# A change to a kernel

A Trainium2 kernel in raw Bass. Each change is traced through the code before it is run; then its result is given, and at the end why.

## The inputs

From the reference program:

~~~python
D_MODEL = 1024
BATCH = 1
SEQ = 512
DEPTH = 1
HEAD_DIM = 64
A_HEADS = 8
A_Q_RANK = 256
A_V_LATENT = 128
IDX_HEADS = 8
IDX_DIM = 64
B_HEADS = 8
D_FF = 2816
MAX_TOPK = 256
Q_BLOCK = 128
ROPE_THETA = 10000.0
EPS = 1e-6
A_WIDTH = A_HEADS * HEAD_DIM
B_WIDTH = B_HEADS * HEAD_DIM
IN_SPLITS = (A_Q_RANK, HEAD_DIM, A_V_LATENT, IDX_DIM, IDX_HEADS,
             B_WIDTH, B_WIDTH, B_WIDTH, D_MODEL, D_MODEL)
IN_COLS = sum(IN_SPLITS)
CHUNK = 64
D_MIX = D_MODEL
M_HEADS = 4
M_WIDTH = D_MIX // 2
M_HEAD_DIM = M_WIDTH // M_HEADS
CONV_WIDTH = 4
A_HEADS_2 = 4
A_WIDTH_2 = D_MIX - M_WIDTH
A_HEAD_DIM = A_WIDTH_2 // A_HEADS_2
A_QK_DIM = A_HEAD_DIM // 2
IN_SIZES = (2 * M_WIDTH, M_WIDTH, M_WIDTH, M_HEADS, M_HEADS, A_WIDTH_2, A_WIDTH_2, A_WIDTH_2)
IN_COLS_2 = sum(IN_SIZES)
IN_SPLITS_2 = tuple(int(s) for s in np.cumsum(IN_SIZES)[:-1])
N_GROUPS = 4
EXPERTS_PER_GROUP = 8
N_EXPERTS = N_GROUPS * EXPERTS_PER_GROUP
TOP_K = 2
D_EXPERT = D_MODEL // 2
def setup_inputs(seed=0):
    out = dict(first_inputs(seed))
    for name, value in second_inputs(seed + 1).items():
        if name != "x":
            out[name + "_2"] = value
    return out
def setup_inputs(seed=0):
    import zlib
    import numpy as np
    out = dict(_drawn_inputs(seed))
    spreads = {}
    factors = {'g_cq': 3.033,
     'g_q_a': 5.344,
     'g_k_a': 6.546,
     'g_ffn2': 3.176,
     'norm1_w_2': 2.833,
     'b_igate_2': 64.0,
     'conv_b_2': 37.592,
     'm_norm_w_2': 40.44,
     'q_norm_w_2': 5.538,
     'k_norm_w_2': 5.764,
     'lambda_k1_2': 64.0,
     'a_norm_w_2': 33.112,
     'b_group_2': 29.056,
     'b_expert_2': 39.336,
     'norm2_w_2': 8.0}
    for name, (base, spread) in spreads.items():
        noise = np.random.default_rng([zlib.crc32(name.encode()), seed]).standard_normal(out[name].shape)
        drawn = base * np.exp(spread * noise) if base else spread * noise
        out[name] = __import__('jax').numpy.asarray(drawn.astype(out[name].dtype))
    for name, factor in factors.items():
        out[name] = (out[name] * factor).astype(out[name].dtype)
    return out
~~~

## The kernel

This version passes the check below. Parts that the changes do not touch are left out, as marked.

~~~python
import collections
import contextlib
import functools
import itertools
import numpy as np
import concourse.bass as bass
from concourse import mybir
F32 = mybir.dt.float32
F32R = mybir.dt.float32r
I32 = mybir.dt.int32
ALU = mybir.AluOpType
ACT = mybir.ActivationFunctionType
# ... lines 13 to 37 left out
def shape_constants():
# ... lines 39 to 41 left out
    m["ident"] = r == c
# ... lines 43 to 64 left out
class Step:
    def __init__(self, kind, **what):
        self.kind = kind
        self.key = self.unit = self.bank = self.y = self.gain = None
        self.n = self.m = self.k = self.i = 0
        for name in what:
            object.__setattr__(self, name, what[name])
class Use:
    def __init__(self, t, before, at):
        self.t, self.before, self.at = t, before, at
class Ring:
    def __init__(self, tiles):
        self.slots = collections.deque([t, None, n] for n, t in enumerate(tiles))
    def take(self, until):
        t, before, at = self.slots.popleft()
# ... lines 80 to 87 left out
        before, self.until[n] = self.until[n], until
# ... lines 89 to 100 left out
    def did(self, stream, *key, by=1):
        name = stream if by == 16 else self.OWN.get(stream, self.engine)
        n = self.n[name] = self.n.get(name, 0) + by
        if not self.real:
            assert (stream,) + key not in self.at, (stream, key)
            self.at[(stream,) + key] = name, n
        assert self.at[(stream,) + key] == (name, n)
        return self.sem(name), by
    def after(self, stream, *key):
        if not self.real:
            return None, 1
        name, n = self.at[(stream,) + key]
        return self.sem(name), n
class Nothing:
    def then_inc(self, sem, by):
        return self
# ... lines 117 to 119 left out
    def wait_ge(self, sem, value):
        if self.e is not None and self.passed.get(id(sem), 0) < value:
            self.passed[id(sem)] = value
            self.e.wait_ge(sem, value)
    def matmul(self, *a, **k):
        return self.e.matmul(*a, **k) if self.e is not None else Nothing()
    def transpose(self, *a, **k):
        return self.e.transpose(*a, **k) if self.e is not None else Nothing()
    def activation(self, *a, **k):
        return self.e.activation(*a, **k) if self.e is not None else Nothing()
    def preload_act_table_set(self, *a, **k):
        return self.e.preload_act_table_set(*a, **k) if self.e is not None else Nothing()
    def tensor_tensor(self, *a, **k):
        return self.e.tensor_tensor(*a, **k) if self.e is not None else Nothing()
# ... lines 134 to 149 left out
    def memset(self, *a, **k):
        return self.e.memset(*a, **k) if self.e is not None else Nothing()
# ... lines 152 to 159 left out
def build(nc, A, out):
    with contextlib.ExitStack() as ctx:
        counts = Counts(nc, ctx)
        did, after = counts.did, counts.after
        place = [(nc.sbuf_base + 63) // 64 * 64]
        names = [0]
        def sb(shape, dt=F32, name="t"):
            names[0] += 1
            size = int(np.prod(shape[1:])) * 4
            t = nc.alloc_sbuf_tensor_at(f"{name}_{names[0]}", shape, dt, offset=place[0])
            place[0] += (size + 63) // 64 * 64
            assert place[0] <= nc.sbuf_usable_end, (name, place[0], nc.sbuf_usable_end)
            return t
        def pair(shape, name="t"):
            return sb(shape, F32R, name + "H"), sb(shape, F32R, name + "L")
        def twice(size, name):
            at = place[0]
            t = sb([128, size], F32, name)
            return t, nc.alloc_sbuf_tensor_at(name + "L", [128, size], F32R, offset=at)
# ... lines 179 to 196 left out
        rstage = nc.alloc_sbuf_tensor_at("rstage", [128, len(RMATS) * 128], F32, offset=nc.sbuf_usable_end // 64 * 64 - 16384)
        moe_top = top_end - 4096 * NMOE
        moe_low = moe_top - 4096 * NLOW
        acc = nc.alloc_sbuf_tensor_at("acc", [128, 512], F32, offset=top_end)
        xsq = [nc.alloc_sbuf_tensor_at(f"xsq{k}", [128, 512], F32, offset=top_end + 2048 + 2048 * k) for k in range(2)]
        cs, sn = [nc.alloc_sbuf_tensor_at(n, [128, 512], F32, offset=top_end - 4096 + 2048 * k) for k, n in enumerate(("cs", "sn"))]
        ang, nn = [nc.alloc_sbuf_tensor_at(n, [128, 512], F32, offset=top_end - 18432 + 2048 * k) for k, n in enumerate(("ang", "nn"))]
        posi = nc.alloc_sbuf_tensor_at("posi", [128, 512], I32, offset=top_end - 14336)
        zero = nc.alloc_sbuf_tensor_at("zero", [128, 1024], F32, offset=top_end - 22528)
# ... lines 206 to 211 left out
        def mat(name):
            return mats[:, MATS.index(name), :]
# ... lines 214 to 733 left out
        def mixer2():
# ... lines 735 to 740 left out
            M.D = sb([128, 1280], F32, "D")
            M.S = pair([128, 1280], "S")
            place[0] = at
            M.ha = ha = pair([128, 4, 512], "ha")
            tiles = rings(3, 3)
            M.mv = mv = pair([128, 4, 512], "mv")
            M.gcol, M.lam = sb([128, 4, 4], F32, "gcol"), sb([128, 4], F32, "lam")
# ... lines 748 to 757 stand in the diff
                convs[m] = dense(steps, ("conv", m), wcols("w_in_2", m * 128, 128), 8, h, ("craw", m), None, n)
            def conv_in(m):
                s = Step("conv_in", m=m, bank=convs[m], y=cv.take(("conv", m)), before=prev[0])
                prev[0] = ("cvt", m, 3)
                convs[m] = s.y
                add(s)
            def conv_split(m):
# ... lines 765 to 787 left out
            def gates_of(hd):
                b = alt[hd % 2]
                add(Step("head_gates", n=hd, bG=banks.take(("mdg", hd, 2), b[0]), bD=banks.take(("mdd", hd, 3), b[1]), bM=banks.take(("em", hd), b[2])))
# ... lines 791 to 807 left out
            def abs_of(hd):
                part("head_abs", hd, s=vals[hd], bM=head[hd].bM)
# ... lines 810 to 814 left out
            def project_if():
                P.b_if = dense(steps, ("if",), wcols("w_if", 0, 128), 8, h, ("fr", 0), "norm", 4)
# ... lines 817 to 820 left out
            def av_rows(kk):
                P.av = P.av or [banks.take(("av", tt), n) for tt, n in enumerate((3, 4, 5, 6))]
                rows_of("av", 3080, kk, P.av)
            add(Step("ones_row"))
            project_if()
            add(Step("gates_in", bank=P.b_if))
            steps.append(Step("norm", gain="norm1", bank=banks.take(("nln", "norm1"), 5)))
            conv(0, 6)
            conv(4, 7)
            conv_in(0)
# ... lines 831 to 836 stand in the diff
            conv_split(4)
            mv_rows(1)
            conv(1, 6)
            conv_in(1)
            add(Step("gates_turn", bank=banks.take(("gcol",), 4)))
            mv_rows(2)
            mv_rows(3)
# ... lines 844 to 853 left out
            part("head_exp_d", 0, bD=head[0].bD)
            part("head_em", 0, bM=head[0].bM)
            part("head_exp_g", 0, bG=head[0].bG)
# ... lines 857 to 869 left out
            part("head_exp_g", 1, bG=head[1].bG)
            part("head_r", 0, s=norms[0])
            part("head_out", 0, s=norms[0])
            part("head_exp_d", 1, bD=head[1].bD)
            scores_of(1)
            part("head_em", 1, bM=head[1].bM)
# ... lines 876 to 885 left out
            part("head_exp_d", 2, bD=head[2].bD)
            part("head_ln", 1, s=vals[1])
            conv(7, 7)
            part("head_em", 2, bM=head[2].bM)
# ... lines 890 to 896 left out
            part("head_exp_g", 2, bG=head[2].bG)
# ... lines 898 to 907 left out
            part("head_exp_d", 3, bD=head[3].bD)
            part("head_ln", 2, s=vals[2])
            part("head_em", 3, bM=head[3].bM)
            part("head_exp_g", 3, bG=head[3].bG)
# ... lines 912 to 1045 left out
            for m in range(8):
                if m == 2:
                    for n in reversed(range(NMOE + NLOW)):
                        t = [nc.alloc_sbuf_tensor_at(f"stage_moe{n}{part}", [128, 1024], dt, offset=moe_low + 4096 * n) for part, dt in (("", F32), ("L", F32R))]
# ... lines 1050 to 1059 left out
        def moe():
# ... lines 1061 to 1119 left out
            for spot in spots:
                over = [k for k, (a, b, _) in enumerate(areas) if a < spot + BIG and spot < b]
                bigs.append((max(over), spot, [areas[k][2] for k in over]))
            bigs.sort()
            large = Ring([nc.alloc_sbuf_tensor_at(f"large{k}", [128, BIG // 4], F32, offset=spot) for k, (_, spot, _) in enumerate(bigs)])
            for k, (_, _, untils) in enumerate(bigs):
# ... lines 1126 to 1155 left out
            def project(n, part):
# ... lines 1157 to 1159 left out
                s.units = [weights(source(n)(name, part), 4, 512, ("mm", "gu", n, j2, part)) for j2, name in enumerate(("w_gate_2", "w_up_2"))]
# ... lines 1161 to 1230 left out
        def pe_program(pe):
            def mm3(o, a, b, start, stop, skip=False):
                pe.matmul(o, a[0], b[0], start=start, stop=False, skip_group_check=skip)
                pe.matmul(o, a[0], b[1], start=False, stop=False, skip_group_check=skip)
                return pe.matmul(o, a[1], b[0], start=False, stop=stop, skip_group_check=skip)
# ... lines 1236 to 1242 left out
            def free(use):
                if use.before:
                    pe.wait_ge(*after(*use.before))
# ... lines 1246 to 1269 left out
            def down(s):
                free(s.bank)
                for k, (u, j) in enumerate(s.chunks):
# ... lines 1273 to 1277 left out
            def norm(s):
# ... lines 1279 to 1281 left out
                pe.matmul(s.bank.t[:, :], mat("ones"), acc[:, :], start=True, stop=True).then_inc(*did("nx", s.gain))
            def columns(s):
                pe.wait_ge(*after("nr", s.gain))
                free(s.bank)
                for tt in range(4):
                    t = pe.transpose(s.bank.t[:, 4 * tt:4 * tt + 4], rn[0:4, 128 * tt:128 * tt + 128], mat("ident")[0:4, 0:4])
# ... lines 1288 to 1299 left out
            def chunk_norm(s):
                pe.wait_ge(*after("csq", *s.key))
                free(s.bank2)
                pe.matmul(s.bank2.t[:, :], mat(s.ones), s.sq.t[:, :], start=True, stop=True).then_inc(*did("cms", *s.key))
            def chunk_turn(s):
                if s.rope:
                    pe.wait_ge(*(after("cg", *s.key) if s.gain is not None else after("cy", *s.key)))
                    free(s.bank3)
                    pe.matmul(s.bank3.t[:, :], mat("perm"), s.y.t[:, :], start=True, stop=True).then_inc(*did("cperm", *s.key))
# ... lines 1309 to 1321 left out
            def mixer1_stage(steps, M):
                for s in steps:
# ... lines 1324 to 1338 left out
                    elif s.kind == "cq_norm":
                        free(s.bank)
                        for k in range(2):
                            pe.wait_ge(*after("cqsq", k))
                            pe.matmul(s.bank.t[:, :], mat("ones"), s.sq[k].t[:, :], start=k == 0, stop=k == 1).then_inc(*did("cqms", k))
# ... lines 1344 to 1362 left out
                    elif s.kind == "turn_p":
                        for e in range(2):
                            pe.wait_ge(*after("prob", n + e))
                            free(s.banks[e])
                            for q in range(i + 1):
                                t = pe.transpose(s.banks[e].t[:, q * 128:(q + 1) * 128], s.p[e].t[:, q * 128:(q + 1) * 128], mat("ident"))
# ... lines 1369 to 1381 left out
                    elif s.kind == "b1":
                        c, po = n // 2, slice(64 * (n % 2), 64 * (n % 2) + 64)
                        pe.wait_ge(*after("qk", c, 1))
                        for j in range(4):
# ... lines 1386 to 1390 left out
                            t = pe.matmul(z.t[:, off:off + 128], rident[:, :], rmats[:, 2, :], start=False, stop=True, skip_group_check=True)
                        t.then_inc(*did("mm", "b1", n))
                    elif s.kind == "b2":
                        pe.wait_ge(*after("sp", n))
                        for j in range(4):
                            bk, off, _ = REG[j]
                            for j2 in range(j, 4):
                                o2, N = REG[j2][2], 512 - 128 * j2
                                at = off + 128 * (j2 - j)
                                for part in M.SP[n % 2]:
                                    t = pe.matmul(s.z[bk].t[:, at:at + N], rmats[:, 0, :] if j2 == j else rmats[:, 1, :], part[:, o2:o2 + N],
                                                  start=False, stop=True, skip_group_check=True)
# ... lines 1403 to 1426 left out
            def mixer2_stage(steps, M):
                for s in steps:
# ... lines 1429 to 1440 left out
                        chunk_turn(s.c)
                    elif s.kind == "barrier":
                        for e in s.events:
                            pe.wait_ge(*after(*e))
                    elif s.kind == "gates_turn":
                        pe.wait_ge(*after("ig",))
                        free(s.bank)
                        for q in range(4):
# ... lines 1449 to 1467 stand in the diff
                        for j in range(4):
                            bk, off, _ = REG[j]
                            N = 512 - 128 * j
                            free(s.zs[bk])
                            t = mm3(s.zs[bk].t[:, off:off + N], both(M.mk[k], slice(None), slice(128 * j, 128 * j + 128)),
                                    both(M.mq[k], slice(None), slice(128 * j, 512)), True, True, skip=True)
                        t.then_inc(*did("mm", "mz", n))
# ... lines 1475 to 1489 left out
                    elif s.kind == "head_norm":
                        pe.wait_ge(*after("hsq", n))
                        free(s.bank)
                        pe.matmul(s.bank.t[:, :], mat("ones"), s.sq.t[:, :], start=True, stop=True).then_inc(*did("hrms", n))
                    elif s.kind == "lam":
                        pe.wait_ge(*after("lprod",))
                        free(s.bank)
                        pe.matmul(s.bank.t[:, 0:2], mat("ones"), M.lam[:, 0:2], start=True, stop=True).then_inc(*did("mm", "lam"))
# ... lines 1498 to 1508 left out
                    elif s.kind == "turn_a":
                        pe.wait_ge(*after("dmix", n))
                        free(s.bank)
                        for q in range(n % 4 + 1):
                            t = pe.transpose(s.bank.t[:, q * 128:(q + 1) * 128], s.p.t[:, q * 128:(q + 1) * 128], mat("ident"))
# ... lines 1514 to 1522 left out
                    elif s.kind == "dfinish":
                        pe.wait_ge(*after("dsq", n))
                        free(s.bank)
                        pe.matmul(s.bank.t[:, :], mat("ones"), s.sq.t[:, :], start=True, stop=True).then_inc(*did("drms", n))
            def expert_steps(steps):
                for s in steps:
                    n = s.n
                    if s.kind == "turn_x":
# ... lines 1531 to 1533 left out
                        for k in range(8):
                            t = pe.transpose(s.bank.t[:, k * BLK:(k + 1) * BLK], rows[:, k // 4, :, k % 4], mat("ident")[0:BLK, 0:BLK])
                        t.then_inc(*did("mm", "xT", n))
                    elif s.kind == "project":
# ... lines 1538 to 1542 left out
                        for j in range(4):
                            for j2, u in enumerate(s.units):
# ... lines 1545 to 1548 left out
                    elif s.kind == "turn_hid":
# ... lines 1550 to 1552 left out
                        for j in range(4):
                            t = pe.transpose(s.bank.t[:, 128 * j:128 * j + 128], cols4[:, :, j], mat("ident"))
# ... lines 1555 to 1579 left out
            def moe_stage(steps, M):
                for s in steps:
# ... lines 1582 to 1584 left out
                    elif s.kind == "factors":
                        pe.wait_ge(*after("acc", "norm2", 7))
                        free(s.bank)
                        for tt in range(4):
                            t = pe.matmul(s.bank.t[:, tt:tt + 1], acc[:, tt * 128:(tt + 1) * 128], mat("ones")[:, 0:1], start=True, stop=True, skip_group_check=True)
                        t.then_inc(*did("mm", "factors"))
                    elif s.kind == "router":
                        pe.wait_ge(*after("lgT",))
                        free(s.bank)
                        for tt in range(4):
                            t = pe.transpose(s.bank.t[:, 36 * tt:36 * tt + 36], M.lgT[:, tt * 128:(tt + 1) * 128], mat("ident")[0:36, 0:36])
                        t.then_inc(*did("mm", "lg36"))
                    elif s.kind == "turn_xT":
                        free(s.bank)
                        for k in range(4):
                            t = pe.transpose(s.bank.t[:, k * 128:(k + 1) * 128], xT[:, 4 * q + k, n * 128:(n + 1) * 128], mat("ident"))
                        t.then_inc(*did("mm", "xt", n, q))
                    elif s.kind == "choose":
# ... lines 1603 to 1606 left out
                        pe.matmul(s.bank.t[:, 0:128], rmats[:, 5, :], a32.rearrange("p a n -> p (a n)"), start=True, stop=False, skip_group_check=True)
                        for t2 in range(3):
                            t = pe.matmul(s.bank.t[:, 32 * t2 + 32:128].rearrange("p (a n) -> p a n", n=32), rones[:, :],
                                          a32[:, t2:t2 + 1, :].broadcast_to([128, 3 - t2, 32]), start=False, stop=t2 == 2, skip_group_check=True)
# ... lines 1611 to 1614 left out
                    elif s.kind == "first":
# ... lines 1616 to 1619 left out
                        for c in range(2):
                            free(s.banks[c])
                            for k in range(4):
                                for tt in range(4):
                                    t = pe.matmul(s.banks[c].t[:, 128 * k:128 * k + 128], xt[:, tt, 512 * c:512 * c + 512].rearrange("p (m k) -> p m k", k=4)[:, :, k],
                                                  M.oh[:, 128 * tt:128 * tt + 128], start=tt == 0, stop=tt == 3, skip_group_check=True)
# ... lines 1626 to 1633 left out
                    elif s.kind == "fold":
                        pe.wait_ge(*after("bd",))
                        free(s.bank)
                        pe.matmul(s.bank.t[:, 0:36], mat("ones")[0:36, :], R["bd"][0:36, :], start=True, stop=True).then_inc(*did("mm", "br"))
# ... lines 1638 to 1657 left out
        def act_program(act):
# ... lines 1659 to 1663 left out
            def free(use):
                if use.before:
                    act.wait_ge(*after(*use.before))
            def round_weights(u):
                act.wait_ge(*after("land%d" % u.raw.at, u.i))
                free(u.high)
                act.activation(u.high.t[:, 0:u.size], u.raw.t[0][:, 0:u.size], ACT.Copy).then_inc(*did("w_hi", u.i))
# ... lines 1671 to 1690 left out
            def operand(s):
                act.wait_ge(*after(*s.ready))
                act.activation(h[0][:, s.k, :], xT[:, s.k, :], ACT.Copy, scale=col(s.gain, s.k)).then_inc(*did("hh", s.gain, s.k))
# ... lines 1694 to 1706 left out
            def chunk_copy(s):
                y, key = s.y.t, s.key
                if not s.times:
                    act.wait_ge(*after("mm", *key))
                    free(s.y)
                    act.activation(y[:, :], s.bank.t[:, :], ACT.Copy).then_inc(*did("cy", *key))
# ... lines 1713 to 1720 left out
            def chunk_turn(s):
# ... lines 1722 to 1727 left out
                act.activation(s.out[0], s.y.t[:, :], ACT.Copy, scale=s.scale).then_inc(*did("chi", *s.key))
            def split_rows(s):
# ... lines 1730 to 1732 left out
                for tt in range(4):
                    act.activation(s.out[0][:, tt, :], s.banks[tt].t[:, :], ACT.Copy, scale=rcol[:, tt, 0:1]).then_inc(*did("hi_" + name, tt))
            def ffn_stage(steps):
                for s in steps:
# ... lines 1737 to 1739 left out
                    elif s.kind == "operands":
                        act.wait_ge(*after("rstage",))
                        act.activation(rmats[:, :, :].rearrange("p a b -> p (a b)"), rstage[:, :], ACT.Copy)
                        act.activation(rident[:, :], mat("ident"), ACT.Copy)
                        act.activation(rones[:, :], mat("ones"), ACT.Copy).then_inc(*did("operands"))
# ... lines 1745 to 1754 left out
                    elif s.kind == "gated":
                        act.wait_ge(*after("hf", *key))
                        act.activation(s.hid[0][:, s.m, :], s.hf.t[:, :], ACT.Copy).then_inc(*did("hidh", *key))
# ... lines 1758 to 1769 left out
            def mixer1_stage(steps, M):
                for s in steps:
# ... lines 1772 to 1796 left out
                    elif s.kind == "cq_norm":
# ... lines 1798 to 1800 left out
                        for k in range(2):
                            act.wait_ge(*after("cqy", k))
                            act.activation(M.cq[0][:, k, :], s.y[k].t[:, :], ACT.Copy).then_inc(*did("cqh", k))
                    elif s.kind == "split_va":
                        act.wait_ge(*after("mm", "vw", 3))
                        act.wait_ge(*after("rcol", "g_mix"))
                        for tt in range(4):
                            act.activation(M.va[0][:, tt, :], s.banks[tt].t[:, 0:128], ACT.Copy, scale=rcol[:, tt, 0:1]).then_inc(*did("hi_va", tt))
                    elif s.kind == "split_wuv":
                        act.wait_ge(*after("wuv_in",))
                        act.activation(M.wuv[0][:, :, :], M.wuvF[:, :, :].rearrange("p (a b) d -> p a (b d)", b=2), ACT.Copy).then_inc(*did("hi_wuv"))
                    elif s.kind == "amask0":
                        act.activation(M.amask[:, 0:128], mat("tru"), ACT.Copy, scale=NEG).then_inc(*did("amask0"))
# ... lines 1814 to 1826 left out
                    elif s.kind == "turn_p":
                        for e in range(2):
# ... lines 1829 to 1832 left out
                            act.activation(M.PT[0][:, 0:i + 1, s.k + e, :], src, ACT.Copy).then_inc(*did("pth", n + e))
                    elif s.kind == "values":
# ... lines 1835 to 1837 left out
                        act.activation(M.ol[0][:, :], s.bank.t[:, :], ACT.Copy).then_inc(*did("olh", n))
                    elif s.kind == "expand":
                        for c2 in range(2):
                            act.wait_ge(*after("mm", "expand", n, c2))
                            for e2 in range(2):
                                pp = slice(64 * e2, 64 * e2 + 64)
                                act.activation(M.ya[0][pp, 2 * s.g + c2, i * 128:(i + 1) * 128], s.banks[c2].t[pp, 128 * e2:128 * e2 + 128],
                                               ACT.Copy).then_inc(*did("yah", n, c2, e2))
                    elif s.kind == "split_qk":
# ... lines 1847 to 1849 left out
                        act.activation((M.qb, M.kb)[s.k][0][:, :], s.y.t[:, :], ACT.Copy, scale=(0.125, 1.0)[s.k]).then_inc(*did("qkh", n, s.k))
# ... lines 1851 to 1862 left out
                    elif s.kind == "b1_split":
                        act.wait_ge(*after("bsp", n, 2))
                        act.activation(M.SPH[n % 2][:, :], M.T[n % 2][0][:, :], ACT.Copy).then_inc(*did("sph", n))
# ... lines 1866 to 1871 left out
                    elif s.kind == "b2_split":
                        act.wait_ge(*after("bexp", n, 2))
                        act.activation(M.SPH[n % 2][:, :], M.T[n % 2][0][:, :], ACT.Copy).then_inc(*did("weights_bh", n))
                    elif s.kind == "b3_split":
                        c, pp = n // 2, slice(64 * (n % 2), 64 * (n % 2) + 64)
                        act.wait_ge(*after("mm", "b3", n))
                        act.activation(M.yb[0][pp, c, :], s.bank.t[pp, :], ACT.Copy).then_inc(*did("ybh", n))
# ... lines 1879 to 1885 left out
                    elif s.kind == "split_mg":
# ... lines 1887 to 1890 left out
                        act.activation(M.mg[0][:, m, :], s.mt.t[:, :], ACT.Copy).then_inc(*did("mgh", m))
            def mixer2_stage(steps, M):
                for s in steps:
# ... lines 1894 to 1912 left out
                    elif s.kind == "barrier":
                        for e in s.events:
                            act.wait_ge(*after(*e))
                    elif s.kind == "gates_log":
                        act.wait_ge(*after("fr", 1))
                        act.activation(M.br[:, :], M.fr[:, :], ACT.Abs).then_inc(*did("brow", 0))
                        act.wait_ge(*after("brow", 0))
                        table("log_exp")
# ... lines 1921 to 1926 stand in the diff
                        act.activation(s.y.t[:, :], s.y.t[:, :], ACT.Silu).then_inc(*did("csilu", m))
                        act.wait_ge(*after("csilu", m))
                        if s.held:
                            act.wait_ge(*after(*s.held))
                        act.activation(s.out[0][:, :], s.y.t[:, :], ACT.Copy, scale=s.scale).then_inc(*did("convh", m))
                    elif s.kind == "so_log":
                        y = s.y.t
                        act.wait_ge(*after("sor", n))
# ... lines 1935 to 1938 left out
                    elif s.kind == "head_em":
                        act.wait_ge(*after("mm", "bM", n))
# ... lines 1941 to 1943 left out
                        act.activation(M.em[:, :], s.bM.t[:, :], ACT.Exp, scale=-1.0).then_inc(*did("em", n))
                    elif s.kind == "head_exp_d":
                        act.wait_ge(*after("gcol",))
                        act.wait_ge(*after("mm", "bD", n))
# ... lines 1948 to 1950 left out
                        for j in range(4):
                            o = REG[j][2]
                            act.activation(M.D[:, o:o + 128], s.bD.t[:, 128 * j:128 * j + 128], ACT.Exp, bias=M.gcol[:, j, n:n + 1], scale=-1.0).then_inc(*did("mdd", n, j))
                    elif s.kind == "head_exp_g":
                        act.wait_ge(*after("mm", "bG", n))
                        if n:
                            act.wait_ge(*after("ms", n - 1))
                        for j in range(3):
                            o, N = REG[j][2], 512 - 128 * j
                            act.activation(M.D[:, o + 128:o + N], s.bG.t[:, 128 * j + 128:512], ACT.Exp, bias=M.gcol[:, j, n:n + 1], scale=-1.0).then_inc(*did("mdg", n, j))
                    elif s.kind == "head_split":
# ... lines 1962 to 1964 left out
                        act.activation(M.S[0][:, :], M.D[:, :], ACT.Copy).then_inc(*did("msh", n))
# ... lines 1966 to 1987 left out
                    elif s.kind == "head_out":
                        act.wait_ge(*after("hg", n))
                        act.activation(M.hm[0][:, n, :], s.s.y.t[:, :], ACT.Copy).then_inc(*did("hmh", n))
# ... lines 1991 to 1994 left out
                    elif s.kind == "dlogits":
                        W = 128 * (n % 4 + 1)
                        for c, p in enumerate((s.p0, s.p1)):
# ... lines 1998 to 2001 left out
                    elif s.kind == "turn_a":
# ... lines 2003 to 2006 left out
                        act.activation(M.PT[0][:, 0:i + 1, 128 * i:128 * i + 128], s.bank.t[:, 0:128 * i + 128].rearrange("p (q n) -> p q n", n=128), ACT.Copy).then_inc(*did("dpth", n))
                    elif s.kind == "dvalues":
                        act.wait_ge(*after("mm", "dval", n))
                        free(s.y)
                        act.activation(s.y.t[:, :], s.bank.t[:, :], ACT.Copy).then_inc(*did("dy", n))
# ... lines 2012 to 2014 left out
                    elif s.kind == "dfinish":
# ... lines 2016 to 2019 left out
                        act.activation(M.ha[0][:, n, :], s.y.t[:, :], ACT.Copy, scale=1.0 - (0.8 - 0.6 * 1.0)).then_inc(*did("hah", n))
            def expert_steps(steps):
                for s in steps:
                    n = s.n
                    if s.kind == "project":
                        if s.i == 1:
# ... lines 2026 to 2029 left out
                            act.activation(M3.gu[n % 2][:, :], s.bank.t[:, :], ACT.Copy, scale=M3.rs[:, n:n + 1]).then_inc(*did("gucopy", n))
# ... lines 2031 to 2037 left out
                    elif s.kind == "down":
# ... lines 2039 to 2043 left out
                        act.activation(rows_of_block(n)[:, 0:512], s.bank.t[0:BLK, :], ACT.Copy).then_inc(*did("yo", n, 0))
                        if n == NB - 1:
                            act.wait_ge(*after("mm", "dn", n, 3, 1))
                            act.activation(rows_of_block(n)[:, 512:1024], s.bank.t[BLK:2 * BLK, :], ACT.Copy).then_inc(*did("yo", n, 1))
# ... lines 2048 to 2050 left out
            def moe_stage(steps, M):
                for s in steps:
# ... lines 2053 to 2059 left out
                    elif s.kind == "router_copy":
                        act.wait_ge(*after("mm", "router"))
                        act.activation(M.lgT[:, :], s.bank.t[0:36, :], ACT.Copy).then_inc(*did("lgT"))
                    elif s.kind == "turn_xT":
                        act.wait_ge(*after("mm", "xt", n, q))
                        act.activation(xt[:, n, 512 * q:512 * q + 512], s.bank.t[:, :], ACT.Copy).then_inc(*did("xt", n, q))
# ... lines 2066 to 2071 left out
                    elif s.kind == "first":
                        act.wait_ge(*after("gain_in", 7))
                        for c in range(2):
                            act.wait_ge(*after("mm", "first", c))
                            for k in range(4):
                                t = act.activation(M.xF2[:, :, 4 * c + k, :], s.banks[c].t[:, 128 * k:128 * k + 128].rearrange("p (e n) -> p e n", e=2),
                                                   ACT.Copy, scale=gain2[:, 4 * c + k:4 * c + k + 1])
# ... lines 2079 to 2109 left out
        def dve_program(dve):
            state = {"unit": 0, "rt": 1}
            def free(use):
                if use.before:
                    dve.wait_ge(*after(*use.before))
# ... lines 2115 to 2128 left out
            def low(L, src, H, scale=1.0):
                if scale == 1.0:
                    return dve.tensor_tensor(L, src, H.bitcast(F32), ALU.subtract)
                return dve.scalar_tensor_tensor(L, src, scale, H.bitcast(F32), ALU.mult, ALU.subtract)
# ... lines 2133 to 2160 left out
            def chunk_turn(s):
# ... lines 2162 to 2173 left out
                low(s.out[1], y[:, :], s.out[0], s.scale).then_inc(*did("c", *key))
# ... lines 2175 to 2180 left out
            def rope_tables():
# ... lines 2182 to 2194 left out
                for j, c in enumerate((c1, c2, c3)):
# ... lines 2196 to 2205 left out
            def ffn_stage(steps):
                for s in steps:
# ... lines 2208 to 2221 left out
                    elif s.kind == "gated":
# ... lines 2223 to 2229 left out
                        low(s.hid[1][:, s.m, :], s.hf.t[:, :], s.hid[0][:, s.m, :]).then_inc(*did("hid", *key))
# ... lines 2231 to 2241 left out
            def mixer1_stage(steps, M):
                for s in steps:
# ... lines 2244 to 2269 left out
                    elif s.kind == "cq_norm":
# ... lines 2271 to 2274 left out
                        for k in range(2):
                            dve.wait_ge(*after("cqh", k))
                            low(M.cq[1][:, k, :], s.y[k].t[:, :], M.cq[0][:, k, :]).then_inc(*did("cqn", k))
# ... lines 2278 to 2282 left out
                    elif s.kind == "split_wuv":
                        dve.wait_ge(*after("hi_wuv",))
                        low(M.wuv[1][:, :, :], M.wuvF[:, :, :].rearrange("p (a b) d -> p a (b d)", b=2), M.wuv[0][:, :, :]).then_inc(*did("wuv"))
# ... lines 2286 to 2294 left out
                    elif s.kind == "score":
# ... lines 2296 to 2305 left out
                        if n == 7:
                            dve.wait_ge(*after("sc", i, n))
                            dve.scalar_tensor_tensor(sc[:, i * 128:], mat("tru"), NEG, sc[:, i * 128:], ALU.mult, ALU.add).then_inc(*did("scm", i))
# ... lines 2309 to 2318 left out
                    elif s.kind == "turn_p":
                        for e in range(2):
                            src = s.banks[e].t[:, 0:128 * (i + 1)].rearrange("p (s n) -> p s n", n=128)
                            dve.wait_ge(*after("pth", n + e))
                            low(M.PT[1][:, 0:i + 1, s.k + e, :], src, M.PT[0][:, 0:i + 1, s.k + e, :]).then_inc(*did("pt", n + e))
                    elif s.kind == "values":
                        dve.wait_ge(*after("olh", n))
                        low(M.ol[1][:, :], s.bank.t[:, :], M.ol[0][:, :]).then_inc(*did("ol", n))
                    elif s.kind == "expand":
                        for c2 in range(2):
                            for e2 in range(2):
                                pp, at = slice(64 * e2, 64 * e2 + 64), slice(i * 128, (i + 1) * 128)
                                dve.wait_ge(*after("yah", n, c2, e2))
                                low(M.ya[1][pp, 2 * s.g + c2, at], s.banks[c2].t[pp, 128 * e2:128 * e2 + 128], M.ya[0][pp, 2 * s.g + c2, at]).then_inc(*did("ya", n, c2, e2))
# ... lines 2333 to 2336 left out
                    elif s.kind == "split_qk":
# ... lines 2338 to 2342 left out
                        low(t[1][:, :], s.y.t[:, :], t[0][:, :], (0.125, 1.0)[s.k]).then_inc(*did("qk", n, s.k))
# ... lines 2344 to 2348 left out
                    elif s.kind == "b1_split":
                        dve.wait_ge(*after("sph", n))
                        low(M.T[n % 2][1][:, :], M.T[n % 2][0][:, :], M.SPH[n % 2][:, :]).then_inc(*did("sp", n))
                    elif s.kind == "b2_split":
                        dve.wait_ge(*after("weights_bh", n))
                        low(M.T[n % 2][1][:, :], M.T[n % 2][0][:, :], M.SPH[n % 2][:, :]).then_inc(*did("weights_b", n))
                    elif s.kind == "b3_split":
                        c, pp = n // 2, slice(64 * (n % 2), 64 * (n % 2) + 64)
                        dve.wait_ge(*after("ybh", n))
                        low(M.yb[1][pp, c, :], s.bank.t[pp, :], M.yb[0][pp, c, :]).then_inc(*did("yb", n))
# ... lines 2359 to 2371 left out
                    elif s.kind == "split_mg":
                        dve.wait_ge(*after("mgh", m))
                        low(M.mg[1][:, m, :], s.mt.t[:, :], M.mg[0][:, m, :]).then_inc(*did("mg", m))
            def mixer2_stage(steps, M):
                for s in steps:
# ... lines 2377 to 2393 left out
                    elif s.kind == "square":
                        square(s)
                    elif s.kind == "split_rows":
                        split_rows(s)
                    elif s.kind == "barrier":
                        for e in s.events:
                            dve.wait_ge(*after(*e))
# ... lines 2401 to 2406 stand in the diff
                        dve.wait_ge(*after("nr", "norm1"))
                        dve.tensor_tensor(fr[:, :], s.bank.t[32:36, :], rn[32:36, :], ALU.mult).then_inc(*did("fr", "r"))
                        dve.tensor_tensor(ir[:, :], s.bank.t[0:4, :], rn[0:4, :], ALU.mult).then_inc(*did("fr", 0))
                        dve.wait_ge(*after("fr", "r"))
                        dve.tensor_scalar(fr[:, :], fr[:, :], col("bf")[0:4, :], None, ALU.add).then_inc(*did("fr", 1))
                        dve.wait_ge(*after("fr", 0))
                        dve.tensor_scalar(ir[:, :], ir[:, :], col("bi")[0:4, :], None, ALU.add).then_inc(*did("ir"))
                    elif s.kind == "gates_scan":
                        ir, fr, br, mr = M.ir, M.fr, M.br, M.mr
                        dve.wait_ge(*after("brow", 2))
                        dve.scalar_tensor_tensor(fr[:, :], fr[:, :], 0.0, br[:, :], ALU.min, ALU.subtract).then_inc(*did("fr", 2))
                        dve.wait_ge(*after("fr", 2))
                        dve.wait_ge(*after("ones_row",))
                        dve.tensor_tensor_scan(br[:, :], mr[:, :], fr[:, :], 0.0, ALU.mult, ALU.add).then_inc(*did("fr", 3))
                        dve.wait_ge(*after("fr", 3))
# ... lines 2422 to 2424 left out
                        dve.tensor_tensor_scan(fr[:, :], ir[:, :], ir[:, :], 0.0, ALU.max, ALU.max).then_inc(*did("gmax"))
                        dve.wait_ge(*after("gmax",))
                        dve.tensor_tensor(mr[:, :], br[:, :], fr[:, :], ALU.add).then_inc(*did("mrow"))
# ... lines 2428 to 2444 left out
                    elif s.kind == "conv_split":
                        dve.wait_ge(*after("convh", m))
                        low(s.out[1][:, :], s.y.t[:, :], s.out[0][:, :], s.scale).then_inc(*did("conv", m))
# ... lines 2448 to 2457 left out
                    elif s.kind == "head_split":
                        dve.wait_ge(*after("msh", n))
                        low(M.S[1][:, :], M.D[:, :], M.S[0][:, :]).then_inc(*did("ms", n))
# ... lines 2461 to 2479 left out
                    elif s.kind == "head_out":
                        dve.wait_ge(*after("hmh", n))
                        low(M.hm[1][:, n, :], s.s.y.t[:, :], M.hm[0][:, n, :]).then_inc(*did("hm", n))
# ... lines 2483 to 2503 left out
                    elif s.kind == "turn_a":
                        i = n % 4
                        dve.wait_ge(*after("dpth", n))
                        low(M.PT[1][:, 0:i + 1, 128 * i:128 * i + 128], s.bank.t[:, 0:128 * i + 128].rearrange("p (q n) -> p q n", n=128),
                            M.PT[0][:, 0:i + 1, 128 * i:128 * i + 128]).then_inc(*did("dpt", n))
                    elif s.kind == "dfinish":
# ... lines 2510 to 2513 left out
                        low(M.ha[1][:, n, :], y[:, :], M.ha[0][:, n, :], 1.0 - (0.8 - 0.6 * 1.0)).then_inc(*did("ha", n))
# ... lines 2515 to 2519 left out
            def wide(ap, shape, axis=2):
                return ap.unsqueeze(axis).broadcast_to(shape)
# ... lines 2522 to 2531 left out
            def choose(s, M):
# ... lines 2533 to 2544 left out
                for q, v_ in enumerate(("v1", "v2")):
# ... lines 2546 to 2584 left out
                then(dve.tensor_tensor(R["Br"].rearrange("p (q a) n -> p q a n", q=2), R["B"][:, :, :].rearrange("p (q a) n -> p q a n", q=2),
                                       rcol[:, :, 0].unsqueeze(1).unsqueeze(3).broadcast_to([128, 2, 4, K]), ALU.mult))
# ... lines 2587 to 2658 left out
                            dve.tensor_tensor(xt[:, tt, 512 * c:512 * c + 512], s.banks[i].t[:, :], xt[:, tt, 512 * c:512 * c + 512], ALU.add).then_inc(*did("add", n, i))
# ... lines 2660 to 2662 left out
            def moe_stage(steps, M):
                for s in steps:
                    if s.kind == "fold":
                        dve.tensor_scalar(R["bd"][0:36, :], mat("ident")[0:36, 0:36], col("b_r")[0:36, :], None, ALU.mult).then_inc(*did("bd"))
# ... lines 2667 to 2794 left out
        def sp_program(sp):
            def load(u, reg=None):
# ... lines 2797 to 2804 left out
                for n, (at, src) in enumerate(u.parts):
# ... lines 2806 to 2825 left out
            for i, (t, before) in enumerate(M3.yy):
# ... lines 2827 to 2922 left out
~~~

## The check

Each version is built for the chip and then run in the instruction-level simulator with its race detector on. The run must end, and the outputs must be finite and agree with the reference within bounds. A version can fail by a data race, a semaphore race, a deadlock, NaN or inf, wrong values, a read of memory that it has not written, or a refusal by the build. The simulator fills memory that was never written with NaN and refuses most reads of bytes that still belong to an earlier tile. The race detector takes semaphore waits and drains, with what follows from them, as order. Queue order serves between TensorE's matmuls and transposes, except in the row-tile case below; on another engine it does not order a compute instruction's write after an earlier compute instruction's read, whatever the distance. It also counts as data races, when nothing orders them, two engines on one PSUM bank and 32-partition quadrant, reads included; two matmuls from different row tiles of one tiling mode into one bank and quadrant; and two Pool instructions in which different Q7 cores both read or both write the same 16 partitions, the cores being counted from each operand's start partition. A wait on an engine's compute instruction covers its earlier compute instructions. Most reads of SBUF or PSUM bytes last written under another tensor's name are refused, padding included.

## Change 1, to the kernel above

~~~diff
--- before.py
+++ after.py
@@ -748,10 +748,13 @@
             M.aq, M.ak = [pair([128, 512], "aq")], [pair([128, 512], "ak")]
             mark2 = place[0]
             assert moe_top >= mark2 - 8192
+            rows_place = place[0]
             M.ir, M.fr, M.br, M.mr = [sb([4, 512], F32, "row") for _ in range(4)]
+            M.gmr = [nc.alloc_sbuf_tensor_at(f"gate_rows{k}", [128, 512], F32R, offset=rows_place + 2048 * k)[64:100, :] for k in (1, 3)]
             M.raw, cv = sb([128, 515], F32, "raw"), ring(2, [128, 512], "cv")
             M.mq, M.mk = [pair([128, 512], "mq") for _ in range(2)], [pair([128, 512], "mk") for _ in range(2)]
             sos, M.em = ring(2, [128, 512], "so"), sb([128, 512], F32, "em")
+            M.sel = sb([128, 4], F32R, "sel")
             assert place[0] <= top_end
             convs, so, prev = {}, {}, [None]
             def conv(m, n):
@@ -831,6 +834,7 @@
             factor_columns(steps, "norm1", 5)
             add(Step("gates_log"))
             add(Step("gates_scan"))
+            add(Step("gates_split"))
             mv_rows(0)
             conv_in(4)
             conv_split(0)
@@ -1449,19 +1453,20 @@
                             t = pe.transpose(s.bank.t[:, 4 * q:4 * q + 4], M.ir[:, 128 * q:128 * q + 128], mat("ident")[0:4, 0:4])
                         t.then_inc(*did("mm", "gcol"))
                     elif s.kind == "head_gates":
-                        sel = mat("ident")[0:4, n:n + 1].broadcast_to([4, 128])
-                        pe.wait_ge(*after("gmax",))
+                        sel = M.sel[64:100, n:n + 1].broadcast_to([36, 128])
+                        pe.wait_ge(*after("sel",))
+                        pe.wait_ge(*after("gmax_lo",))
                         free(s.bD)
                         pe.wait_ge(*after("operands",))
-                        pe.matmul(s.bD.t[:, :], sel, M.fr[:, :], start=True, stop=False, skip_group_check=True)
+                        pe.matmul(s.bD.t[:, :], sel, M.gmr[0][:, :], start=True, stop=False, skip_group_check=True)
                         for j in range(4):
                             t = pe.matmul(s.bD.t[:, 128 * j:128 * j + 128], rident[:, :], rpos, start=False, stop=j == 3, skip_group_check=True)
                         t.then_inc(*did("mm", "bD", n))
-                        pe.wait_ge(*after("mrow",))
+                        free(s.bG)
+                        pe.matmul(s.bG.t[:, :], sel, M.gmr[0][:, :], start=True, stop=True).then_inc(*did("mm", "bG", n))
+                        pe.wait_ge(*after("mrow_lo",))
                         free(s.bM)
-                        pe.matmul(s.bM.t[:, :], sel, M.mr[:, :], start=True, stop=True).then_inc(*did("mm", "bM", n))
-                        free(s.bG)
-                        pe.matmul(s.bG.t[:, :], sel, M.fr[:, :], start=True, stop=True).then_inc(*did("mm", "bG", n))
+                        pe.matmul(s.bM.t[:, :], sel, M.gmr[1][:, :], start=True, stop=True).then_inc(*did("mm", "bM", n))
                     elif s.kind == "head_scores":
                         k = n % 2
                         pe.wait_ge(*after("conv", 4 + n))
@@ -1921,6 +1926,11 @@
                         act.activation(M.br[:, :], M.br[:, :], ACT.Exp, scale=-1.0).then_inc(*did("brow", 1))
                         act.wait_ge(*after("brow", 1))
                         act.activation(M.br[:, :], M.br[:, :], ACT.Ln, bias=col("one")[0:4, :]).then_inc(*did("brow", 2))
+                    elif s.kind == "gates_split":
+                        act.wait_ge(*after("gmr_zero",))
+                        for k, name in enumerate(("gmax", "mrow")):
+                            act.wait_ge(*after(name))
+                            act.activation(M.gmr[k][0:4, :], (M.fr, M.mr)[k][:, :], ACT.Copy).then_inc(*did(name + "_hi"))
                     elif s.kind == "conv_split":
                         act.wait_ge(*after("cvt", m, 3))
                         table("silu")
@@ -2401,6 +2411,14 @@
                     elif s.kind == "ones_row":
                         dve.memset(M.mr[:, :], 1.0).then_inc(*did("ones_row"))
                         dve.memset(M.raw[:, 0:3], 0.0).then_inc(*did("raw_zero"))
+                        for k in range(2):
+                            t = dve.memset(M.gmr[k].bitcast(F32), 0.0)
+                        t.then_inc(*did("gmr_zero"))
+                        dve.tensor_tensor(M.sel[64:100, :], mat("ident")[64:100, 64:68], mat("ident")[64:100, 96:100], ALU.add).then_inc(*did("sel"))
+                    elif s.kind == "gates_split":
+                        for k, name in enumerate(("gmax", "mrow")):
+                            dve.wait_ge(*after(name + "_hi"))
+                            low(M.gmr[k][32:36, :], (M.fr, M.mr)[k][:, :], M.gmr[k][0:4, :]).then_inc(*did(name + "_lo"))
                     elif s.kind == "gates_in":
                         ir, fr = M.ir, M.fr
                         dve.wait_ge(*after("mm", "if"))
~~~

### Trace

1. Hunks in order.
   - Allocation: `M.gmr` is two `[128, 512]` F32R tensors laid over the second and fourth row buffers (`k in (1, 3)`) and sliced to partitions 64 to 99. `M.sel` is `[128, 4]` F32R.
   - Schedule: a `gates_split` step follows `gates_scan`.
   - PE `head_gates`: `sel` becomes 36 rows from partition 64. The moving operand becomes `M.gmr`. bG now comes before bM, and the waits become `sel`, `gmax_lo` and `mrow_lo`.
   - ACT `gates_split`: the high parts go into `M.gmr[k][0:4]`, signalled `_hi`.
   - DVE `ones_row`: two memsets and one add that forms `sel`. DVE `gates_split`: the low parts go into `M.gmr[k][32:36]`, signalled `_lo`.

2. Does the overlay collide with the rows? `M.ir, M.fr, M.br, M.mr` are `[4, 512]` F32, 2048 bytes each, a multiple of 64, starting at `rows_place`. If `place[0]` is 64-aligned, `sb` uses it directly, and it begins aligned by `// 64 * 64` and is advanced in units of 64. So `gate_rows1` has the offset of `fr` and `gate_rows3` that of `mr`. The rows use partitions 0 to 3 and the slices use 64 to 99. No byte is shared, so neither tensor overwrites the other.

3. Who first writes the 36 partitions? `dve.memset(M.gmr[k].bitcast(F32), 0.0)` covers 64 to 99 of both under the same tensor names, before any read. Rows 68 to 95 stay zero, so the matmul over 36 rows meets no unwritten memory. `sel` is written over `[64:100, :]`, all four columns. Rows 100 to 127 are never written and never read.

4. Is `sel` the right selector? `ident[64:100, 64:68]` has ones at partition 64+i, column i. `ident[64:100, 96:100]` has ones at partition 96+i, column i. Their sum for column n has ones at 64+n and 96+n, so the product is high row n plus low row n. Rows n = 0 and n = 3 both come out as intended. Both inputs of this add start at partition 64, and so does its output.

5. Is the matmul legal? Stationary and moving operands both start at partition 64 with K = 36 and both are F32R. Partition 64 is an allowed row start, and 36 rows fit in 64 to 127. In the bD bank it is followed by `rident` with K = 128, which is a different tiling mode, not another row tile of one mode. All three `sel` matmuls use the same row position.

6. Is the order sound? ACT waits `gmr_zero`, then `gmax`, writes 64 to 67 and increments `gmax_hi`. DVE waits that, subtracts and increments `gmax_lo`. PE waits `gmax_lo`, which through this chain covers the high write and the memset. For k = 1 the same runs with `mrow`, and PE waits `mrow_lo` before bM. The memset's increment sits on the second memset only; a wait on an engine's compute instruction covers its earlier compute instructions, so the first is covered too. DVE overwrites 96 to 99 after its own memset, but the `gmax_hi` wait already follows `gmr_zero` through ACT.

7. Can the waits form a circle? ACT `gates_split` needs `gmax` and `mrow`, which DVE makes in `gates_scan`, one step earlier. DVE `gates_split` then needs the two `_hi` signals, and ACT does not need `_lo` between them. ACT passes k = 0 and k = 1 without DVE's help. The bG move puts `free(s.bG)` ahead of bM; for head 0 and head 1 the printed schedule has ACT taking `head_em` before `head_exp_g`, and the semaphores of the bD, bM and bG matmuls are looked up by key. No circle shows in the printed lines. Whether later left-out lines rewrite `fr` or `mr` is not visible.

8. Are the engine operands of `gates_split` legal? ACT has one tensor input, `M.fr` at partition 0, and an output at partition 64. Moving an input between 32-aligned starts has a precedent in form, on DVE: `fr[:, :]` at 0 is written from `s.bank.t[32:36, :]` and `rn[32:36, :]`. This one stands.

9. Now the DVE line: `low(M.gmr[k][32:36, :], (M.fr, M.mr)[k][:, :], M.gmr[k][0:4, :])`. The scale is the default 1.0, so `low` issues `dve.tensor_tensor(L, src, H.bitcast(F32), ALU.subtract)`. Resolved for k = 0: L is SBUF partitions 96 to 99, `src` is `M.fr` in SBUF partitions 0 to 3, and H is `gate_rows1` partitions 64 to 67, because index 0 of the slice `[64:100]` is partition 64. For k = 1, `M.mr` starts at 0 and H again at 64. So both tensor inputs lie in SBUF and start in quadrants 0 and 2.

10. Is that pair allowed? The Trainium skill's VectorE page says the compiler back end compares the start partitions of the SBUF inputs of `tensor_tensor` and refuses the instruction with NCC_IBIR297 when they differ. The same page names such an instruction as one that can hang the chip with a later Vector instruction. The output's start is not what is compared, so 96 does not matter; the inputs 0 and 64 do.

11. Do the other two-input uses avoid this? In `gates_in` the inputs are `s.bank.t[32:36, :]`, in PSUM, and `rn[32:36, :]`. In `expand`, source and high part share `pp` and the source is PSUM. In `gates_scan`, `br`, `fr`, `ir` and `mr` all start at 0. The added `low` is therefore a new operand pairing. Had the high rows begun at partition 0, both inputs would have agreed; the `[64:100, :]` slice is what separates them.

12. Space, briefly: `M.sel` adds 64 bytes and the overlay none. The total cannot be formed, and the assertion against `top_end` faces only that small growth.

13. Weighing: ordering, initialisation, selector arithmetic and matmul placement all hold in the printed lines. The one fault is the DVE subtract with SBUF inputs starting at partitions 0 and 64. It is present on every schedule and is met at build time, before any run could show a race or a value. The forecast is a refusal by the build. The remaining doubt is whether this builder enforces the compiler's rule.

Verdict before the run: the build refuses it (chance of passing: 11 in 100).

### Result

The version passed the check. It also gave the right result on a Trainium2 chip.

## Why change 1 passed

A near version read memory that it had not written, or went out of bounds:

~~~text
RuntimeError: Attempt to read data for sbuf tensor gate_rows1float32r_193 (id: 150) accessed memory that's potentially conflicting with
  - gate_rows1float32_191 (line 753, 
~~~

From that version to this one:

~~~diff
--- before.py
+++ after.py
@@ -751,6 +751,5 @@
             rows_place = place[0]
             M.ir, M.fr, M.br, M.mr = [sb([4, 512], F32, "row") for _ in range(4)]
-            split = [[nc.alloc_sbuf_tensor_at(f"gate_rows{k}{dt.name}", [128, 512], dt, offset=rows_place + 2048 * k) for k in (1, 3)] for dt in (F32, F32R)]
-            M.gz, M.gmr = [[t[64:100, :] for t in ts] for ts in split]
+            M.gmr = [nc.alloc_sbuf_tensor_at(f"gate_rows{k}", [128, 512], F32R, offset=rows_place + 2048 * k)[64:100, :] for k in (1, 3)]
             M.raw, cv = sb([128, 515], F32, "raw"), ring(2, [128, 512], "cv")
             M.mq, M.mk = [pair([128, 512], "mq") for _ in range(2)], [pair([128, 512], "mk") for _ in range(2)]
@@ -2414,5 +2413,5 @@
                         dve.memset(M.raw[:, 0:3], 0.0).then_inc(*did("raw_zero"))
                         for k in range(2):
-                            t = dve.memset(M.gz[k], 0.0)
+                            t = dve.memset(M.gmr[k].bitcast(F32), 0.0)
                         t.then_inc(*did("gmr_zero"))
                         dve.tensor_tensor(M.sel[64:100, :], mat("ident")[64:100, 64:68], mat("ident")[64:100, 96:100], ALU.add).then_inc(*did("sel"))
~~~

The 36-row matmuls read `M.gmr[0][:, :]` and `M.gmr[1][:, :]`, partitions 64 to 99, but `gates_split` fills only 64 to 67 and 96 to 99. The 28 rows between hold only what the memset wrote.

In the near version, `dve.memset(M.gz[k], 0.0)` wrote them through a separate F32 tensor over the same bytes. The message names the F32R tensor `gate_rows1float32r` as the one read and `gate_rows1float32` as conflicting. The check states the rule: most reads of bytes last written under another tensor's name are refused. The message does not name the reader; likely it is the bD matmul. `dve.memset(M.gmr[k].bitcast(F32), 0.0)` keeps one tensor and changes only the view.

The subtract `low(M.gmr[k][32:36, :], (M.fr, M.mr)[k][:, :], M.gmr[k][0:4, :])` has SBUF inputs at partitions 0 and 64. The VectorE page says the compiler back end refuses that; this build did not, and nothing printed shows that comparison being run. On the page's hang model the k = 1 subtract is held, since its 64 differs from the preceding first input's quadrant 0. A later instruction writing SBUF from partition 0 is held too, because the last output started at 96. The next Vector instruction is not printed. The chip run gave the right result.

The trace in hindsight. Steps 10 and 13 went wrong together. The operand resolution of step 9 is right and step 10 reports the page rightly, but the page's `NCC_IBIR297` refusal became the forecast without a check that this build applies that comparison. Step 13 named that doubt yet called the fault "present on every schedule" and "met at build time", which the result refutes. No printed line makes the builder compare the start partitions of `low`.

Step 10 also mentioned the hang without applying its own condition. With R at quadrant 0 and W at quadrant 3 after the first subtract, the k = 1 subtract is held by its second input, so the pair is not exposed. That could be worked out before the run.

Step 7 has a false statement: for head 1 the printed order is `part("head_exp_g", 1, bG=head[1].bG)` before `part("head_em", 1, bM=head[1].bM)`; only heads 0, 2 and 3 take `head_em` first. No circle follows from this.

Step 3 closed the real risk with its words about the same tensor names.

To carry over. When a change zeroes part of an overlaid F32R operand so that a wider matmul may read it, check that the memset goes through a view of the very tensor read. For VectorE inputs in different quadrants, apply the page's `held()` to the neighbouring instructions, and do not treat its compiler refusal as certain for this build.
